# A change to a kernel

A Trainium2 kernel in raw Bass. Each change is traced through the code before it is run; then its result is given, and at the end why.

## The inputs

From the reference program:

~~~python
D_MODEL = 1024
BATCH = 1
SEQ = 512
DEPTH = 1
N_Q_HEADS = 8
N_KV_HEADS = 2
HEAD_DIM = 64
ATTN_WIDTH = N_Q_HEADS * HEAD_DIM
WINDOW = 128
BLOCK = 128
CONV_WIDTH = D_MODEL - ATTN_WIDTH
CONV_K = 3
QKV_COLS = (N_Q_HEADS + 2 * N_KV_HEADS) * HEAD_DIM
IN_COLS = QKV_COLS + 3 * CONV_WIDTH
N_EXPERTS = 32
TOP_K = 4
D_FF = D_MODEL
SWIGLU_ALPHA = 1.702
SWIGLU_LIMIT = 7.0
MOE_BLOCK = 128
EPS = 1e-5
kernel_name = "hymba_conv_swa_sink_alibi_moe"
_drawn_inputs = setup_inputs
def setup_inputs(seed: int = 0) -> dict:
    key = jax.random.key(seed)
    ks = jax.random.split(key, 16)
    f32 = jnp.float32
    nrm = lambda k, shape, scale: jax.random.normal(k, shape, f32) * scale
    return {
        'x': nrm(ks[0], (BATCH, SEQ, D_MODEL), 1.0),
        'g_mix': 1.0 + nrm(ks[1], (DEPTH, D_MODEL), 0.02),
        'w_in': nrm(ks[2], (DEPTH, D_MODEL, IN_COLS), D_MODEL ** -0.5),
        'conv_w': nrm(ks[3], (DEPTH, CONV_K, CONV_WIDTH), CONV_K ** -0.5),
        'sinks': nrm(ks[4], (DEPTH, N_Q_HEADS), 0.5),
        'g_attn_out': 1.0 + nrm(ks[5], (DEPTH, ATTN_WIDTH), 0.02),
        'g_conv_out': 1.0 + nrm(ks[6], (DEPTH, CONV_WIDTH), 0.02),
        'w_out': nrm(ks[7], (DEPTH, D_MODEL, D_MODEL), D_MODEL ** -0.5),
        'g_ffn': 1.0 + nrm(ks[8], (DEPTH, D_MODEL), 0.02),
        'w_router': nrm(ks[9], (DEPTH, D_MODEL, N_EXPERTS), D_MODEL ** -0.5),
        'b_router': nrm(ks[10], (DEPTH, N_EXPERTS), 0.01),
        'w1': nrm(ks[11], (DEPTH, N_EXPERTS, D_MODEL, 2 * D_FF), D_MODEL ** -0.5),
        'b1': nrm(ks[12], (DEPTH, N_EXPERTS, 2 * D_FF), 0.02),
        'w2': nrm(ks[13], (DEPTH, N_EXPERTS, D_FF, D_MODEL), D_FF ** -0.5),
        'b2': nrm(ks[14], (DEPTH, N_EXPERTS, D_MODEL), 0.02),
        'g_final': 1.0 + nrm(ks[15], (D_MODEL,), 0.02),
    }
def setup_inputs(seed=0):
    import zlib
    import numpy as np
    out = dict(_drawn_inputs(seed))
    spreads = {}
    factors = {'b1': 6.77, 'b2': 7.859, 'g_final': 2.865}
    for name, (base, spread) in spreads.items():
        noise = np.random.default_rng([zlib.crc32(name.encode()), seed]).standard_normal(out[name].shape)
        drawn = base * np.exp(spread * noise) if base else spread * noise
        out[name] = __import__('jax').numpy.asarray(drawn.astype(out[name].dtype))
    for name, factor in factors.items():
        out[name] = (out[name] * factor).astype(out[name].dtype)
    return out
~~~

## The kernel

This version passes the check below. Parts that the changes do not touch are left out, as marked.

~~~python
from contextlib import ExitStack
import concourse.bass as bass
from concourse import mybir
F32 = mybir.dt.float32
F32R = mybir.dt.float32r
BF16 = mybir.dt.bfloat16
I32 = mybir.dt.int32
U32 = mybir.dt.uint32
ALU = mybir.AluOpType
ACT = mybir.ActivationFunctionType
AX_X = mybir.AxisListType.X
P = 128
D = 1024
SEQ = 512
TB = SEQ // P
KT = D // P
# ... lines 17 to 24 left out
QKV_TILES = QKV // P
E = 32
TOPK = 4
FF = 1024
# ... lines 29 to 45 left out
LIST_BLOCKS = SEQ // P
LIST_RANKS = SEQ + P
MAX_OVERFLOW = 32
OVF_ROWS = MAX_OVERFLOW
KINDS = "BBSS" + "BBSBSBS" * 4
BIG = [kind == "B" for kind in KINDS]
N_BIG = sum(BIG)
HALF = P // 2
QUARTER = P // 4
MANY = HALF + QUARTER
PART = MANY * KT
HALVES, QUARTERS = range(2)
# ... lines 58 to 63 stand in the diff
W_OUT_EARLY = tuple(c for c in range(KT) if c not in W_OUT_LATE)
W_OUT_ORDER = (0, 1, 2, 3, 6, 7, 4, 5)
# ... lines 66 to 72 left out
def layer_kernel(nc, x, g_mix, w_in, conv_w, sinks, g_attn_out, g_conv_out, w_out,
                 g_ffn, w_router, b_router, w1, b1, w2, b2, g_final, out):
    ctx = ExitStack()
    with ctx:
        def sb(name, shape, dt=F32):
            return ctx.enter_context(nc.sbuf_tensor(name, shape, dt))
        def sb_r(name, shape, offset, dt=F32R):
            return nc.alloc_sbuf_tensor_at(name, shape, dt, offset=offset)
        def sem(name):
            return ctx.enter_context(nc.semaphore(name))
# ... lines 83 to 86 left out
        X = sb("X", [P, TB, D])
# ... lines 88 to 108 left out
        rowsT = sb_r("rowsT", [P, KT, MANY], work_at + 2 * PART * 4, F32)
# ... lines 110 to 113 left out
        iota_r = sb_r("iota_r", [P, P], work_at + 3 * PART * 4, F32)
        pick = sb_r("pick", [P, 2, TB, P], work_at + 3 * PART * 4 + P * 4, BF16)
# ... lines 116 to 119 left out
        bias_split = sb("bias_split", [3 * E, 2 * FF + D], BF16)
        expert_sel = sb("expert_sel", [3 * E, E], BF16)
        bias_sel = sb("bias_sel", [3 * E, 2, P], BF16)
        ident = sb("ident", [P, P])
        earlier = sb("earlier", [P, P], BF16)
        ones_bf = sb("ones_bf", [P, P], BF16)
        ones_col = sb("ones_col", [P, 1])
        upto = sb("upto", [E, E], BF16)
        ident_bf = sb("ident_bf", [E, 3, E], BF16)
        iota_e = sb("iota_e", [P, E])
        iota_o = sb("iota_o", [OVF_ROWS, 1])
        eps_col = sb("eps_col", [P, 1])
        table_use = sb("table_use", [P, 1])
# ... lines 133 to 138 stand in the diff
        sink_b = sb("sink_b", [P, HEADS])
        stat = sb("stat", [P, 80])
# ... lines 141 to 152 left out
        own_rank = sb("own_rank", [P, TB, 2])
        tok_value = sb("tok_value", [P, TB, 2], BF16)
        tok_static = sb("tok_static", [P, PICKED], I32)
# ... lines 156 to 161 left out
        slots = sb("slots", [P, LIST_BLOCKS + 1, E, 2], I32)
# ... lines 163 to 168 left out
        expert_no = sb("expert_no", [E, 1], BF16)
        sort_f = sb("sort_f", [E, 8])
        in_place = sb("in_place", [E, E], BF16)
        diag = sb("diag", [E, 2, E], BF16)
# ... lines 173 to 175 left out
        ovf_nb16 = sb("ovf_nb16", [E, OVF_ROWS], BF16)
        ovf_tab = sb("ovf_tab", [OVF_ROWS, OVF_W], I32)
        ovf_row = sb("ovf_row", [1, OVF_ROWS * OVF_W], I32)
        ps = ctx.enter_context(nc.psum_tensor("ps", [P, 8, 512], F32))
# ... lines 180 to 182 left out
        def weight_tile(m):
# ... lines 184 to 186 left out
            else:
                n, part = (m - QKV_TILES) // 3, (m - QKV_TILES) % 3
                c0 = (1, 2, 0)[part] * CW + n * P
                raw, low, at = w_conv_sb, w_lo_conv, ((n % 2) * 3 + part) * KT * P
# ... lines 191 to 193 left out
        bias_raw = ring1[0:3 * E, spare + HEADS * 2 * P:spare + HEADS * 2 * P + 2 * FF]
        w_qkv_sb = ring2[:, 0:KT * QKV].rearrange("p (k c) -> p k c", k=KT)
# ... lines 196 to 201 stand in the diff
        qT = mixer[:, 0:4 * SEQ].rearrange("p (a t) -> p a t", a=HEADS // 2)
        convT = mixer[:, 4 * SEQ:8 * SEQ].rearrange("p (c t) -> p c t", c=CT)
# ... lines 204 to 233 left out
        X_SUM, X_STD, X_R, A_STD, C_STD, H_SUM, H_STD, H_R, F_SUM, F_STD, F_R = range(0, 11 * TB, TB)
# ... lines 235 to 239 left out
        gains_in, small_in = sem("gains_in"), sem("small_in")
# ... lines 241 to 244 left out
        dve_step, act_step, pool_step = sem("dve_step"), sem("act_step"), sem("pool_step")
# ... lines 246 to 260 left out
        oproj_done, x2_half, std2_ready, h2_ready = sem("oproj_done"), sem("x2_half"), sem("std2_ready"), sem("h2_ready")
        h2_turned, h2_stored, tokens_ready = sem("h2_turned"), sem("h2_stored"), sem("tokens_ready")
# ... lines 263 to 268 stand in the diff
        slots_ready, sel_ready = sem("slots_ready"), sem("sel_ready")
        cur_copied, cur_ready = sem("cur_copied"), sem("cur_ready")
        rows_in, rows_cleared = sem("rows_in"), sem("rows_cleared")
        rows_turned, rows_ready = sem("rows_turned"), sem("rows_ready")
# ... lines 273 to 300 left out
        def last_in(r):
            return E * PER - 1 - (E * PER - 1 - r) % RING
# ... lines 303 to 309 stand in the diff
        def expert_blocks(run):
            for i in range(E):
# ... lines 312 to 323 left out
        def _(sp):
            with nc.allow_non_contiguous_dma(reason="small parameter columns"):
                for t in range(TB):
                    sp.dma_start(X[:, t, :], x[0, t * P:(t + 1) * P, :]).then_inc(x_in[t], 16)
# ... lines 328 to 340 left out
                for odd in range(2):
                    sp.dma_start(sink_b[:, odd * HEADS // 2:(odd + 1) * HEADS // 2],
                                 sinks[0].rearrange("(a b) -> b a", b=2)[odd].partition_broadcast(P)).then_inc(small_in, 16)
                sp.dma_start(g_attn[:, :], g_attn_out[0].rearrange("(c p) -> p c", p=P)).then_inc(small_in, 16)
                sp.dma_start(conv_wc[:, :, :], conv_w[0].rearrange("w (c p) -> p w c", p=P)).then_inc(small_in, 16)
                sp.dma_start(g_conv[:, :], g_conv_out[0].rearrange("(c p) -> p c", p=P)).then_inc(small_in, 16)
                sp.dma_start(gain_ffn[:, :], g_ffn[0].partition_broadcast(P)).then_inc(small_in, 16)
# ... lines 348 to 353 stand in the diff
                sp.dma_start(ring(r, 2).rearrange("p j n -> p (j n)"), src[:, k // 2, :]).then_inc(slot_in[r], 16)
            def load_w2(e, k, r):
                src = w2[0, e].rearrange("(s p j) n -> p s (j n)", p=P, j=2 * W2_K)
                sp.dma_start(ring(r, 2).rearrange("p j n -> p (j n)"), src[:, k // 2, :]).then_inc(slot_in[r], 16)
            def load_first(*slots):
                for n in slots:
                    e, k = divmod(n, KT)
                    load_w1(e, k, n)
# ... lines 362 to 368 left out
            for part, c in enumerate(W_OUT_LATE):
                sp.wait_ge(part_done, 3 * (CT - 1) + part + 1)
                load_w_out(c, wout_last if part else wout_late)
            for t in range(TB):
                sp.dma_start(X[:, t, :], x[0, t * P:(t + 1) * P, :]).then_inc(x_in[t], 16)
# ... lines 374 to 388 left out
            load_first(0, 2)
            sp.wait_ge(sums_done, 1)
            load_first(14)
# ... lines 392 to 400 stand in the diff
                load(i, i % 2)
            for k in range(0, W2_SLOTS, 2):
# ... lines 403 to 437 left out
        def _(pe):
            mm = pe.matmul
# ... lines 440 to 487 left out
            def scores_of(n, g):
                k0 = 0 if n else 1
# ... lines 490 to 514 left out
            def attend(n):
                k0 = 0 if n else 1
# ... lines 517 to 605 left out
            def group_sums():
                pe.wait_ge(osqs_ready, TB)
                pe.wait_ge(csqs_ready, 1)
                for half, src in enumerate((attn_sqs, conv_sq[:, 0, :])):
                    for t in range(TB):
                        ins = mm(ps[:, 4, half * TB + t:half * TB + t + 1], src[:, t * P:(t + 1) * P], ones_col[:, :],
                                 start=True, stop=True)
                ins.then_inc(sums_done, 1)
            def turn_h2(t):
# ... lines 615 to 617 left out
                elif t < TB - 1:
                    pe.wait_ge(h2T_a, t)
                    pe.wait_ge(h2T_b, t)
# ... lines 621 to 627 stand in the diff
                if t == 0:
                    pe.wait_ge(wrt_ready, 1)
                elif t == 1:
                    pe.wait_ge(x2_half, 2 * TB - 1)
                else:
                    pe.wait_ge(chosen_ready, t - 1)
                logits = ps[:, LOGIT_BANKS[t % 2], 0:E]
                for k in range(KT):
                    ins = mm(logits, xnT[:, k, t * P:(t + 1) * P], w_rt[:, k, :],
                             start=(k == 0), stop=(k == KT - 1))
                ins.then_inc(logits_done, 1)
            def rank(t):
                pe.wait_ge(chosen_ready, t + 1)
# ... lines 641 to 647 stand in the diff
                    ins = mm(own, ones_bf[:, :], chosen_cum[:, t, :], start=False, stop=True)
                ins.then_inc(rank_done, 1)
# ... lines 650 to 652 left out
            def w1_bias(big, parity):
                for b, at in ((B_GLU, 0), (B_LIN, FF)):
                    for half in range(2):
                        mm(ps[half * HALF:(half + 1) * HALF, b, :], bias_sel[:, parity, half * HALF:(half + 1) * HALF],
                           bias_split[:, at + half * 512:at + (half + 1) * 512], start=True, stop=False)
                for q in range(4 if big else 0):
                    mm(ps[q * QUARTER:(q + 1) * QUARTER, B_BOTH, :], bias_sel[:, parity, q * QUARTER:(q + 1) * QUARTER],
# ... lines 660 to 672 left out
            rank(0)
            rank(1)
# ... lines 675 to 708 stand in the diff
                                       gathered[0:MANY, k * P:(k + 1) * P], ident[0:MANY, 0:MANY])
                ins.then_inc(rows_turned, 1)
            def turn(src, big, done):
                for c in range(6 if big else 4):
                    ins = pe.transpose(ps[:, B_T + c // 4, c % 4 * P:(c % 4 + 1) * P], src[:, c * P:(c + 1) * P], ident[:, :])
                ins.then_inc(done, 1)
            def x_of_lines(k):
                return rowsT[:, k, 0:HALF], rowsT[:, k, HALF:MANY]
            def x_of_parts(k):
                return blockT[:, k % 4, k // 4 * HALF:(k // 4 + 1) * HALF], blockT[:, 4 + k % 2, k // 2 * QUARTER:(k // 2 + 1) * QUARTER]
            def turn_block(i):
                pe.wait_ge(rows_in, fetches(i))
                if i == 1:
                    pe.wait_ge(rows_ready, 2)
                elif i:
                    pe.wait_ge(actT_ready, 2 * (i - 1))
                if i < PICKED:
                    turn_lines()
                else:
                    turn(gathered, BIG[i], rows_turned)
            def turn_act_of(i):
                pe.wait_ge(actv_ready, i + 1)
                if i == E - 1:
                    pe.wait_ge(actT_ready, 2 * i)
# ... lines 733 to 743 stand in the diff
                            for half in range(2):
                                ins = mm(ps[half * HALF:(half + 1) * HALF, b, :], x_of(k)[0], ring(r)[:, 0, at + half * 512:at + (half + 1) * 512],
                                         start=False, stop=(k == KT - 1))
                                if b == B_LIN and not big:
                                    ins.then_inc(slot_used, 3)
                    for k in range(k0, k0 + GROUP if big else k0):
                        w = ring(slot(k)[0])[:, 0, :]
                        for q in range(4):
                            mm(ps[q * QUARTER:(q + 1) * QUARTER, B_BOTH, :], x_of(k)[1], quarter_cols(w, q),
                               start=False, stop=(k == KT - 1), tile_position=(0, q * QUARTER)).then_inc(slot_used, 1 + q // 2)
            def w2_product(big, parity, slot, bank):
                for half in range(2):
                    mm(ps[half * HALF:(half + 1) * HALF, bank, :], bias_sel[:, parity, half * HALF:(half + 1) * HALF],
                       bias_split[:, 2 * FF + half * 512:2 * FF + (half + 1) * 512], start=True, stop=False).then_inc(w2_begun, 1 if big else 3)
# ... lines 758 to 762 left out
                for at in range(0, len(steps), GROUP):
                    for s, j in steps[at:at + GROUP]:
# ... lines 765 to 767 left out
                        for half in range(2):
                            ins = mm(ps[half * HALF:(half + 1) * HALF, bank, :], actT[:, s % 2 * W2_K + j, s // 2 * HALF:(s // 2 + 1) * HALF],
                                     ring(r)[:, 0, j * D + half * 512:j * D + (half + 1) * 512], start=False, stop=((s, j) == steps[-1]))
                            if j == W2_K - 1 and not big:
                                ins.then_inc(slot_used, 3)
                    for s, j in steps[at:at + GROUP if big else at]:
                        for q in range(4):
                            ins = mm(ps[q * QUARTER:(q + 1) * QUARTER, bank + 1, 0:256], actT[:, 4 + j, s * QUARTER:(s + 1) * QUARTER],
                                     ring(slot(s)[0])[:, 0, j * D + q * 256:j * D + (q + 1) * 256], start=False, stop=((s, j) == steps[-1]),
                                     tile_position=(0, q * QUARTER))
# ... lines 778 to 784 stand in the diff
                                 start=(t == 0 and part == 0), stop=(t == TB - 1 and part == 1))
                ins.then_inc(tok_summed, 1)
            def first_product(i, parity):
                if i:
                    pe.wait_ge(cur_ready, i + 1)
                    pe.wait_ge(glu_ready, i)
# ... lines 791 to 799 stand in the diff
            def compute(i, parity):
                first_product(i, parity)
                if i < E - 1:
                    turn_block(i + 1)
                if i:
                    if i >= 2:
                        pe.wait_ge(y_ready, i - 1)
                    else:
# ... lines 808 to 814 stand in the diff
            def overflow(o, i):
                pe.wait_ge(rows_ovf, (o + 1) * 32)
                pe.wait_ge(y_ready, i)
                pe.wait_ge(actT_ready, i * 2)
                turn(gathered, True, rows_turned)
                pe.wait_ge(rows_ready, i * 2 + 2)
                pe.wait_ge(cur_ready, i + 1)
                def slot(c):
                    return c, slot_in[spare_slot(c)], (o + 1) * 16 + landed[spare_slot(c)]
                w1_bias(True, 0)
                w1_product(True, 0, slot, x_of_parts)
# ... lines 826 to 831 left out
        def _(dve):
# ... lines 833 to 865 left out
            def bias_rest(part):
                raw, at = bias_parts[part]
                cols = slice(at, at + raw.shape[1])
                dve.wait_ge(bias_hi, part + 1)
                v.tensor_tensor(bias_split[E:2 * E, cols], raw[E:2 * E, :], bias_split[E:2 * E, cols], ALU.subtract)
                v.tensor_tensor(raw[2 * E:3 * E, :], raw[2 * E:3 * E, :], bias_split[2 * E:3 * E, cols], ALU.subtract).then_inc(bias_res, 1)
            def bias_low(part):
                raw, at = bias_parts[part]
                cols = slice(at, at + raw.shape[1])
                dve.wait_ge(bias_mid, part + 1)
                v.tensor_tensor(bias_split[2 * E:3 * E, cols], raw[2 * E:3 * E, :], bias_split[2 * E:3 * E, cols], ALU.subtract).then_inc(biases_ready, 1)
# ... lines 877 to 921 left out
            def low_mix(t):
                dve.wait_ge(mix_hi, t + 1)
                rows = slice(t * P, (t + 1) * P)
# ... lines 925 to 931 stand in the diff
                s0 = k0 * P
# ... lines 933 to 969 left out
                for at in (1, 3):
# ... lines 971 to 974 left out
                    v.tensor_copy(probsT[:, 2 * c:2 * c + 2, k0:2, :],
                                  ps[:, 5, :].rearrange("p (h k t) -> p h k t", h=2, k=2)[:, :, k0:2, :]).then_inc(pT_dve, 1)
# ... lines 977 to 996 left out
            def second_norm(t):
                dve.wait_ge(std2_ready, t + 1)
                if t >= 2:
                    dve.wait_ge(h2_stored, 16 * t)
# ... lines 1001 to 1010 left out
            def select(t):
# ... lines 1012 to 1019 left out
                then(v.tensor_tensor(onehot[:, t, :, :], iota_e[:, :].unsqueeze(1).to_broadcast([P, TOPK, E]),
                                     top_e[:, t, :].unsqueeze(2).to_broadcast([P, TOPK, E]), ALU.is_equal))
                with nc.allow_low_precision(reason="sums of zeros and ones, at most 4"):
                    then(v.tensor_reduce(chosen[:, t, :], onehot[:, t, :, :].rearrange("p k e -> p e k"), AX_X, ALU.add))
                    v.tensor_tensor(chosen_cum[:, t + 1, :], chosen_cum[:, t, :], chosen[:, t, :], ALU.add).then_inc(chosen_ready, 1)
# ... lines 1025 to 1027 left out
                v.tensor_scalar(entry[:, t, :, 1:2].bitcast(F32), top_x[:, t, :].unsqueeze(2), rt_small[:, t, 2:3], None, ALU.mult).then_inc(entries_ready, 1)
            def place(first, end):
# ... lines 1030 to 1042 stand in the diff
            low_w_out(4)
            low_w_out(5)
# ... lines 1045 to 1060 left out
            place(0, 2)
            turned_h2(3)
            second_norm(3)
            select(2)
# ... lines 1065 to 1071 stand in the diff
            COUNT, KEY, RANK, PLACE, SMALL, MORE, BLOCKS = range(7)
            col = [sort_f[:, n:n + 1] for n in range(7)]
# ... lines 1074 to 1078 left out
            then(v.tensor_scalar(in_place[:, :], place_rank[:, :], col[RANK], None, ALU.is_equal))
            then(v.tensor_tensor(ovf_m[:, 2, :], in_place[:, :], iota_e[0:E, :], ALU.mult))
            then(v.tensor_reduce(col[PLACE], ovf_m[:, 2, :], AX_X, ALU.add))
            then(v.tensor_scalar(col[SMALL], col[RANK], float(N_BIG), None, ALU.is_ge))
            v.tensor_scalar(diag[:, 0, :], ident_bf[:, 0, :], col[PLACE], None, ALU.mult)
            then(v.tensor_scalar(diag[:, 1, :], ident_bf[:, 0, :], col[SMALL], None, ALU.mult))
            dve.sem_inc(sort_ready, 1)
# ... lines 1086 to 1091 left out
            v.tensor_copy(ovf_nb16[:, :], col[BLOCKS].to_broadcast([E, OVF_ROWS])).then_inc(nb_ready, 1)
            dve.wait_ge(order_done, 1)
# ... lines 1094 to 1097 left out
            dve.wait_ge(prefix_done, 1)
            then(v.tensor_copy(ovf_m[0:OVF_ROWS, 0:2, :].rearrange("p a e -> p (a e)"), ps[0:OVF_ROWS, 4, 6 * E:8 * E]))
            dve.sem_inc(ovf_ready, 1)
            def pick_third():
# ... lines 1102 to 1106 left out
                for t in range(TB):
                    v.tensor_scalar(pick[:, 0, t, :], iota_r[:, :], own_rank[:, t, 0:1], None, ALU.is_equal).then_inc(pick_ready, 1)
            def third_tokens():
                dve.wait_ge(tok_summed, 2)
                v.tensor_scalar(tok_static[:, PICKED - 1:PICKED], ps[:, 3, 0:1], 16384.0, None, ALU.add).then_inc(tok_ready, 1)
# ... lines 1112 to 1158 left out
            def clamped(i, big, used):
                dve.wait_ge(slot_used, used)
                v.tensor_scalar(width(glu_c, big), width(ps_glu, big), LIMIT, None, ALU.min).then_inc(glu_ready, 1)
# ... lines 1162 to 1181 left out
            def list_tokens():
                dve.wait_ge(slots_in, 16 * 6)
                v.tensor_scalar(slots[:, 2:4, :, 0:1], slots[:, 0:2, :, 0:1], 2, None, ALU.logical_shift_right).then_inc(tokens_ready, 1)
# ... lines 1185 to 1200 left out
            def add_row(k, t):
# ... lines 1202 to 1204 left out
                v.tensor_tensor(X[:, t, :], X[:, t, :], y_rows(k, t), ALU.add).then_inc(sum_ready, 1)
# ... lines 1206 to 1216 left out
            def last_norm(t):
                dve.wait_ge(fstd_ready, t + 1)
                v.reciprocal(stat[:, F_R + t:F_R + t + 1], stat[:, F_STD + t:F_STD + t + 1]).then_inc(dve_final, 1)
# ... lines 1220 to 1229 left out
        def _(act):
# ... lines 1231 to 1236 left out
            def row_std(src, junk, n, total, col, done):
                then(a.activation(junk, src, ACT.Square, accum_out=stat[:, total:total + 1]))
                a.activation(stat[:, col:col + 1], stat[:, total:total + 1], ACT.Sqrt, scale=1.0 / n, bias=eps_col[:, :]).then_inc(done, 1)
            def load_sqrt():
                a.activation(table_use[:, :], eps_col[:, :], ACT.Sqrt)
            def high_tile(m):
# ... lines 1243 to 1252 left out
                a.activation(high, raw, ACT.Copy).then_inc(tile_hi, 1)
            def high_xn(t):
                act.wait_ge(xn_turned, t + 1)
                for b in range(2):
                    a.activation(xnT_hi[:, 4 * b:4 * b + 4, t * P:(t + 1) * P], ps[:, 2 * t + b, :].rearrange("p (k t) -> p k t", k=4),
                                 ACT.Copy).then_inc(xn_hi, 1)
# ... lines 1259 to 1266 left out
            def bias_high(part):
                raw, at = bias_parts[part]
                act.wait_ge((bias1_in, bias2_in)[part], 48)
                a.activation(bias_split[:, at:at + raw.shape[1]], raw, ACT.Copy).then_inc(bias_hi, 1)
            def bias_middle(part):
                raw, at = bias_parts[part]
                act.wait_ge(bias_res, part + 1)
                a.activation(bias_split[2 * E:3 * E, at:at + raw.shape[1]], raw[2 * E:3 * E, :], ACT.Copy).then_inc(bias_mid, 1)
# ... lines 1275 to 1278 left out
            a.activation(qT[:, 0, :], ps[:, 5, :], ACT.Copy).then_inc(proj_act, 1)
# ... lines 1280 to 1287 left out
            a.activation(qT[:, 2, :], ps[:, 7, :], ACT.Copy).then_inc(proj_act, 1)
# ... lines 1289 to 1291 left out
            a.activation(c_gate, ps[:, 5, :], ACT.Copy).then_inc(vT_ready, 1)
# ... lines 1293 to 1296 left out
            a.activation(v_sb, ps[:, 6, :].rearrange("p (t d) -> p t d", t=TB), ACT.Copy).then_inc(proj_act, 1)
# ... lines 1298 to 1302 left out
            def high_w_out(order):
# ... lines 1304 to 1315 left out
                a.activation(w_out_hi[:, W_OUT_PLACES[c], :, :], w_out_sb[:, c, :, :], ACT.Copy).then_inc(wout_hi, 1)
            def high_mix(t):
# ... lines 1318 to 1321 left out
                a.activation(mixT_hi[:, CT:KT, rows], convT[:, :, rows], ACT.Copy).then_inc(mix_hi, 1)
            for n in range(TB):
                k0 = 0 if n else 1
# ... lines 1325 to 1338 left out
                a.activation(c_gate, ps[:, gate_bank(n), :], ACT.Copy).then_inc(c_ready, 1)
# ... lines 1340 to 1343 left out
                for at in (0, 2):
# ... lines 1345 to 1348 left out
                    a.activation(probsT[:, 2 * c:2 * c + 2, k0:2, :],
                                 ps[:, 4, :].rearrange("p (h k t) -> p h k t", h=2, k=2)[:, :, k0:2, :], ACT.Copy).then_inc(pT_act, 1)
# ... lines 1351 to 1361 left out
            a.activation(stat[:, A_STD:A_STD + 2 * TB], ps[:, 4, 0:2 * TB], ACT.Sqrt, scale=1.0 / CW, bias=eps_col[:, :]).then_inc(gstd_ready, 1)
            def turned_h2(t):
                act.wait_ge(h2_turned, t + 1)
                a.activation(xnT[:, 0:4, t * P:(t + 1) * P], ps[:, TURN_BANKS[t], :].rearrange("p (k t) -> p k t", k=4),
                             ACT.Copy).then_inc(h2T_a, 1)
# ... lines 1367 to 1373 left out
            def store_h2(t):
                act.wait_ge(h2_ready, 2 * (t + 1))
                act.dma_start(h2_tiles[t, :, :], normed[:, t % 2, :]).then_inc(h2_stored, 16)
# ... lines 1377 to 1391 left out
            def turned(out, big, done):
                a.activation(out[:, 0:4, :], ps[:, B_T, :].rearrange("p (c t) -> p c t", c=4), ACT.Copy).then_inc(done, 1 if big else 2)
                if big:
# ... lines 1395 to 1401 stand in the diff
                    turned(blockT, big, rows_ready)
            def turned_act(i, big):
                act.wait_ge(act_turned, i + 1)
                turned(actT, big, actT_ready)
            def sigmoid(i, big):
                act.wait_ge(glu_ready, i + 1)
                if not (isinstance(i, int) and i == 0):
                    act.wait_ge(actv_ready, i)
                a.activation(width(sig, big), width(glu_c, big), ACT.Sigmoid, scale=ALPHA).then_inc(sig_ready, 1)
            def gated(big, parity, bank, gates):
                if big:
                    a.activation(gated_y[:, parity, 512:768], ps[:, bank + 1, 0:256], ACT.Copy, scale=gates[:, QUARTERS, 1:2].bitcast(F32))
                a.activation(gated_y[:, parity, 0:512], ps[:, bank, :], ACT.Copy, scale=gates[:, HALVES, 1:2].bitcast(F32)).then_inc(y_ready, 1)
            def result(i, parity, bank):
# ... lines 1416 to 1418 left out
                elif i >= 2:
                    act.wait_ge(y_out[parity], scatters(parity, i - 2))
                gated(BIG[i], parity, bank, slots[:, 0:2, i, :])
            def evacuate(i, parity):
                if i >= 2:
                    result(i - 2, parity, B_Y)
                if i:
                    turned_act(i - 1, BIG[i - 1])
# ... lines 1427 to 1433 stand in the diff
            result(E - 2, 0, B_Y)
            result(E - 1, 1, B_GLU)
# ... lines 1436 to 1445 left out
            for t in range(TB):
                act.wait_ge(sum_ready, (TOPK - 1) * TB + t + 1)
                a.activation(y_rows(1, t), X[:, t, :], ACT.Square, accum_out=stat[:, F_SUM + t:F_SUM + t + 1]).then_inc(act_final, 1)
                act.wait_ge(act_final, t + 1)
                a.activation(stat[:, F_STD + t:F_STD + t + 1], stat[:, F_SUM + t:F_SUM + t + 1], ACT.Sqrt, scale=1.0 / D, bias=eps_col[:, :]).then_inc(fstd_ready, 1)
        @block.gpsimd
        def _(pool):
# ... lines 1453 to 1483 left out
            g.dma_start(list_dram.rearrange("(p r) w -> p (r w)", p=P), list_fill).then_inc(list_written, 16)
# ... lines 1485 to 1511 left out
            for i in range(E):
                rank = bigs(i) if BIG[i] else N_BIG + i - bigs(i)
# ... lines 1514 to 1516 left out
            def select(parity, place):
                g.tensor_copy(bias_sel[:, parity, :], expert_sel[:, place].to_broadcast([3 * E, P])).then_inc(cur_ready, 1)
# ... lines 1519 to 1532 left out
            g.iota(iota_r[:, 0:HALF].rearrange("p (a b) -> p a b", b=8), [[1, 8], [8, 8]], base=-1024, channel_multiplier=0, allow_small_or_imprecise_dtypes=True).then_inc(consts_ready, 1)
# ... lines 1534 to 1549 left out
            def fetch(i):
                if i < PICKED:
                    g.indirect_dma_start(gathered[0:MANY, :], None, h2_dram, bass.IndirectOffsetOnAxis(tok_static[0:MANY, i:i + 1], 0),
                                         bounds_check=last_token, oob_is_err=False).then_inc(rows_in, 16)
                else:
                    fetch_parts(slots[:, 2:4, i, :], BIG[i], rows_in)
            def scatter(i, parity):
                pool.wait_ge(y_ready, i + 1)
                g.indirect_dma_start(y_halves, bass.IndirectOffsetOnAxis(slots[:, HALVES, i, 0:1], 0), gated_y[:, parity, 0:512], None,
                                     bounds_check=last_half_row, oob_is_err=False).then_inc(y_out[parity], 16)
                if BIG[i]:
                    g.indirect_dma_start(y_quarters, bass.IndirectOffsetOnAxis(slots[:, QUARTERS, i, 0:1], 0), gated_y[:, parity, 512:768], None,
                                         bounds_check=last_quarter_row, oob_is_err=False).then_inc(y_out[parity], 16)
# ... lines 1563 to 1570 stand in the diff
            for t in range(TB):
                for k in range(TOPK):
                    g.indirect_dma_start(list_dram, bass.IndirectOffsetOnAxis(row_i[:, t, k:k + 1], 0), entry[:, t, k, :], None,
                                         bounds_check=LIST_RANKS * E - 1, oob_is_err=False).then_inc(list_written, 16)
            pool.wait_ge(tok_ready, 2)
            pool.wait_ge(rows_turned, 2)
            fetch(2)
            pool.wait_ge(list_written, 16 * (1 + TB * TOPK))
            in_sbuf = slots[:, :, :, :].rearrange("p b e w -> p b (e w)")
            for h in range(2):
                g.dma_start(in_sbuf[h * HALF:(h + 1) * HALF, HALVES, :], list_rows[0:HALF, :]).then_inc(slots_in, 16)
            for q in range(4):
                g.dma_start(in_sbuf[q * QUARTER:(q + 1) * QUARTER, QUARTERS, :], list_rows[HALF:MANY, :]).then_inc(slots_in, 16)
# ... lines 1584 to 1591 left out
            def move(i, parity):
                if i >= 2:
                    scatter(i - 2, parity)
                if 0 < i < E - 2:
                    pool.wait_ge(rows_turned, i + 2)
# ... lines 1597 to 1610 left out
            def overflow(o, i):
                base = pool.value_load(ovf_row[0:1, bass.ds(o * OVF_W + 1, 1)], min_val=0, max_val=LIST_RANKS - MANY)
                place = pool.value_load(ovf_row[0:1, bass.ds(o * OVF_W + 3, 1)], min_val=0, max_val=E - 1)
# ... lines 1614 to 1654 left out
~~~

## The check

Each version is built for the chip and then run in the instruction-level simulator with its race detector on. The run must end, and the outputs must be finite and agree with the reference within bounds. A version can fail by a data race, a semaphore race, a deadlock, NaN or inf, wrong values, a read of memory that it has not written, or a refusal by the build. The simulator fills memory that was never written with NaN and refuses most reads of bytes that still belong to an earlier tile. The race detector takes semaphore waits and drains, with what follows from them, as order. Queue order serves between TensorE's matmuls and transposes, except in the row-tile case below; on another engine it does not order a compute instruction's write after an earlier compute instruction's read, whatever the distance. It also counts as data races, when nothing orders them, two engines on one PSUM bank and 32-partition quadrant, reads included; two matmuls from different row tiles of one tiling mode into one bank and quadrant; and two Pool instructions in which different Q7 cores both read or both write the same 16 partitions, the cores being counted from each operand's start partition. A wait on an engine's compute instruction covers its earlier compute instructions. Most reads of SBUF or PSUM bytes last written under another tensor's name are refused, padding included.

## Change 1, to the kernel above

~~~diff
--- before.py
+++ after.py
@@ -58,6 +58,7 @@
 GROUP = 4
 STATIC = 2
 PICKED = 3
+PICK_BANKS = (6, 3)
 OVF_W = 4
 TURNS = (0, 2, 1, 3)
 W_OUT_LATE = (3, 4, 5)
@@ -133,6 +134,7 @@
         w_rt = sb("w_rt", [P, KT, E])
         b_rt = sb("b_rt", [P, E])
         gain_col = sb("gain_col", [P, KT])
+        gain_chunk = sb("gain_chunk", [P, KT])
         conv_wc = sb("conv_wc", [P, CONV_K, CT])
         g_conv = sb("g_conv", [P, CT])
         g_attn = sb("g_attn", [P, CT])
@@ -196,6 +198,10 @@
         w_out_sb = ring2[:, :].rearrange("p (c j n) -> p c j n", c=KT, j=2)
         w_out_lo = ring2_r[:, :].rearrange("p (c j n) -> p c j n", c=KT, j=2)
         w_out_hi = ring1_r[:, KT // 2 * SLOT:].rearrange("p (c j n) -> p c j n", c=KT, j=2)
+        def first_pick(t):
+            if t < 2:
+                return slots[:, :, :, :].rearrange("p b e w -> p (b e w)").bitcast(F32)[:, t * MANY:(t + 1) * MANY]
+            return w_rt[:, :, :].rearrange("p k e -> p (k e)")[:, (t - 2) * MANY:(t - 1) * MANY]
         cur_token = slots[:, LIST_BLOCKS, 0:2, 0:1]
         list_fill = slots[:, :, :, :].rearrange("p b e w -> p (b e w)")
         conv_sq = normed[:, :, :].rearrange("p a (c t) -> p (a c) t", c=2)
@@ -263,6 +269,7 @@
         h2T_a, h2T_b = sem("h2T_a"), sem("h2T_b")
         logits_done, wrt_ready, negtop_ready, gexp_ready = sem("logits_done"), sem("wrt_ready"), sem("negtop_ready"), sem("gexp_ready")
         chosen_ready, rank_done, entries_ready = sem("chosen_ready"), sem("rank_done"), sem("entries_ready")
+        first_pick_ready = sem("first_pick_ready")
         pick_ready, tok_summed, sort_ready, order_done, order_ready = sem("pick_ready"), sem("tok_summed"), sem("sort_ready"), sem("order_done"), sem("order_ready")
         counts_done, nb_ready, prefix_done, ovf_ready, ovf_in = sem("counts_done"), sem("nb_ready"), sem("prefix_done"), sem("ovf_ready"), sem("ovf_in")
         list_written, slots_in, tok_ready = sem("list_written"), sem("slots_in"), sem("tok_ready")
@@ -303,7 +310,7 @@
         def bigs(i):
             return sum(BIG[:i])
         def fetches(upto):
-            return 16 * sum(2 if BIG[i] and i >= STATIC else 1 for i in range(upto + 1))
+            return 16 * sum(2 if BIG[i] and i >= PICKED else 1 for i in range(1, upto + 1))
         def scatters(parity, upto):
             return 16 * sum(1 + BIG[i] for i in range(parity, upto + 1, 2))
         block = ctx.enter_context(nc.Block())
@@ -348,6 +355,8 @@
                 sp.dma_start(w_rt[:, :, :], w_router[0].rearrange("(k p) e -> p k e", p=P)).then_inc(small_in, 16)
                 sp.dma_start(b_rt[:, :], b_router[0].partition_broadcast(P)).then_inc(small_in, 16)
                 sp.dma_start(gain_col[:, :], g_ffn[0].rearrange("(k p) -> p k", p=P)).then_inc(small_in, 16)
+                sp.dma_start(gain_chunk[:, :].rearrange("p (s j) -> p s j", j=2),
+                             g_ffn[0].rearrange("(s p j) -> p s j", p=P, j=2)).then_inc(small_in, 16)
             ids = [0, 1]
             def load_w1(e, k, r):
                 src = w1[0, e].rearrange("(s p j) n -> p s (j n)", p=P, j=2)
@@ -392,9 +401,7 @@
             sp.wait_ge(oproj_done, TB)
             load_first(6, 8)
             sp.wait_ge(oproj_done, 2 * TB)
-            load_first(4, 10)
-            sp.wait_ge(rows_in, fetches(0))
-            load_first(12)
+            load_first(4, 10, 12)
             sp.wait_ge(logits_done, TB)
             load_w2(0, 0, w2_slot(0, 0))
             for i in range(2, E):
@@ -621,7 +628,7 @@
                 turn_rows(X[:, t, :], TURN_BANKS[t]).then_inc(h2_turned, 1)
             def keep_busy(count):
                 for _ in range(count):
-                    mm(ps[:, 3, :], bias_sel[:, 0, :], bias_split[:, 0:512], start=True, stop=True)
+                    mm(ps[:, 1, :], bias_sel[:, 0, :], bias_split[:, 0:512], start=True, stop=True)
             def router(t):
                 pe.wait_ge(h2T_a, t + 1)
                 pe.wait_ge(h2T_b, t + 1)
@@ -641,7 +648,7 @@
                 if t == 0:
                     pe.wait_ge(consts_ready, 2)
                 if t == 2:
-                    pe.wait_ge(pick_ready, 2 * t)
+                    pe.wait_ge(pick_ready, t)
                 own = ps[:, 7, t * E:(t + 1) * E]
                 ins = mm(own, earlier[:, :], chosen[:, t, :], start=True, stop=(t == 0))
                 if t:
@@ -675,34 +682,43 @@
             turn_h2(3)
             router(2)
             router(3)
+            def pick_rows(t, chunks=range(KT)):
+                pe.wait_ge(first_pick_ready, t + 1)
+                for k in chunks:
+                    by_chunk = X[:, t, :].rearrange("p (s q j) -> p s j q", j=2, q=P)
+                    ins = mm(ps[:, PICK_BANKS[k // 4], k % 4 * MANY:(k % 4 + 1) * MANY], by_chunk[:, k // 2, k % 2, :], first_pick(t),
+                             start=(t == 0 and k % 4 == 0), stop=(t == TB - 1 and k % 4 == 3))
+                return ins
+            pe.wait_ge(chosen_ready, 3)
+            pick_rows(0)
+            rank(2)
+            pick_rows(1)
+            rank(3)
             pe.wait_ge(biases_ready, 2)
             pe.wait_ge(cur_ready, 2)
-            keep_busy(2)
-            rank(2)
-            keep_busy(4)
-            rank(3)
-            keep_busy(3)
-            pe.wait_ge(pick_ready, 2 * TB)
-            for e in range(2):
-                for t in range(TB):
-                    for part in range(2):
-                        ins = mm(ps[:, 5, e:e + 1], pick[:, e, t, :], tok_value[:, t, part:part + 1],
-                                 start=(t == 0 and part == 0), stop=(t == TB - 1 and part == 1))
+            keep_busy(1)
+            pick_rows(2)
+            pick_rows(3).then_inc(rows_turned, 1)
+            pe.wait_ge(pick_ready, TB)
+            for t in range(TB):
+                for part in range(2):
+                    ins = mm(ps[:, 5, 1:2], pick[:, 1, t, :], tok_value[:, t, part:part + 1],
+                             start=(t == 0 and part == 0), stop=(t == TB - 1 and part == 1))
             ins.then_inc(tok_summed, 1)
             mm(ps[0:E, 4, 0:1], chosen_cum[:, TB, :], ones_bf[:, 0:1], start=True, stop=True)
             mm(ps[0:E, 4, E:2 * E], ones_bf[:, 0:E], chosen_cum[:, TB, :], start=True, stop=True).then_inc(counts_done, 1)
             pe.wait_ge(biases_ready, 2)
             pe.wait_ge(cur_ready, 1)
             w1_bias(BIG[0], 0)
-            keep_busy(8)
-            pe.wait_ge(sort_ready, 1)
-            mm(ps[0:1, 5, 2 * E:3 * E], expert_no[:, :], in_place[:, :], start=True, stop=True)
-            mm(ps[0:3 * E, 5, 3 * E:4 * E], ident_bf[:, :, :].rearrange("e s f -> e (s f)"), in_place[:, :], start=True, stop=True)
-            mm(ps[:, 5, 4 * E:6 * E], ones_bf[0:E, :], diag[:, :, :].rearrange("e s f -> e (s f)"), start=True, stop=True).then_inc(order_done, 1)
-            keep_busy(5)
-            pe.wait_ge(nb_ready, 1)
-            mm(ps[0:OVF_ROWS, 4, 6 * E:7 * E], ovf_nb16[:, :], upto[:, :], start=True, stop=True)
-            mm(ps[0:OVF_ROWS, 4, 7 * E:8 * E], ovf_nb16[:, :], ident_bf[:, 0, :], start=True, stop=True).then_inc(prefix_done, 1)
+            def order_sums():
+                pe.wait_ge(sort_ready, 1)
+                mm(ps[0:1, 5, 2 * E:3 * E], expert_no[:, :], in_place[:, :], start=True, stop=True)
+                mm(ps[0:3 * E, 5, 3 * E:4 * E], ident_bf[:, :, :].rearrange("e s f -> e (s f)"), in_place[:, :], start=True, stop=True)
+                mm(ps[:, 5, 4 * E:6 * E], ones_bf[0:E, :], diag[:, :, :].rearrange("e s f -> e (s f)"), start=True, stop=True).then_inc(order_done, 1)
+            def overflow_sums():
+                pe.wait_ge(nb_ready, 1)
+                mm(ps[0:OVF_ROWS, 4, 6 * E:7 * E], ovf_nb16[:, :], upto[:, :], start=True, stop=True)
+                mm(ps[0:OVF_ROWS, 4, 7 * E:8 * E], ovf_nb16[:, :], ident_bf[:, 0, :], start=True, stop=True).then_inc(prefix_done, 1)
             def turn_lines():
                 for k in range(KT):
                     ins = pe.transpose(ps[:, B_T + k // 4, k % 4 * MANY:(k % 4 + 1) * MANY],
@@ -733,11 +749,11 @@
                 else:
                     pe.wait_ge(rows_ready, 2 * (i + 2))
                 turn(act_v, BIG[i], act_turned)
-            def w1_product(big, parity, slot, x_of, amid=None):
+            def w1_product(big, parity, slot, x_of, amid={}):
                 for k0 in range(0, KT, GROUP):
-                    if k0 and amid:
-                        amid()
                     for k in range(k0, k0 + GROUP):
+                        if k in amid:
+                            amid[k]()
                         r, done, value = slot(k)
                         pe.wait_ge(done, value)
                         for b, at in ((B_GLU, 0), (B_LIN, FF)):
@@ -778,7 +794,7 @@
                             if j == W2_K - 1:
                                 ins.then_inc(slot_used, 1 + q // 2)
             def third_sums():
-                pe.wait_ge(pick_ready, 3 * TB)
+                pe.wait_ge(pick_ready, 2 * TB)
                 for t in range(TB):
                     for part in range(2):
                         ins = mm(ps[:, 3, 0:1], pick[:, 0, t, :], tok_value[:, t, part:part + 1],
@@ -791,9 +807,14 @@
                     pe.wait_ge(lin_ready, i)
                     w1_bias(BIG[i], parity)
                 pe.wait_ge(rows_ready, 2 * (i + 1))
+                amid = {}
+                if i == 0:
+                    amid = {1: order_sums, 3: overflow_sums, GROUP: third_sums}
+                elif i == 1:
+                    amid = {GROUP: lambda: turn_act_of(0)}
                 w1_product(BIG[i], parity, lambda k: (w1_slot(i, k) % RING, *arrived[w1_slot(i, k)]),
                            x_of_lines if i < PICKED else x_of_parts,
-                           amid=(third_sums, lambda: turn_act_of(0))[i] if i < 2 else None)
+                           amid)
             def second_product(i, parity, bank):
                 pe.wait_ge(actT_ready, 2 * (i + 1))
                 w2_product(BIG[i], parity, lambda k: (w2_slot(i, k) % RING, *arrived[w2_slot(i, k)]), bank)
@@ -808,7 +829,6 @@
                         pe.wait_ge(ovf_ready, 1)
                     second_product(i - 1, 1 - parity, B_Y)
                     turn_act_of(i)
-            turn_block(0)
             expert_blocks(compute)
             pe.wait_ge(lin_ready, E)
             second_product(E - 1, 1, B_GLU)
@@ -925,7 +945,7 @@
                 v.tensor_tensor(attnT_lo[:, :, rows], attnT[:, :, rows], mixT_hi[:, 0:CT, rows].bitcast(F32), ALU.subtract)
                 v.tensor_tensor(convT_lo[:, :, rows], convT[:, :, rows], mixT_hi[:, CT:KT, rows].bitcast(F32), ALU.subtract).then_inc(mix_lo, 1)
             dve.wait_ge(alibi_ready, 1)
-            dve.wait_ge(small_in, 16 * 9)
+            dve.wait_ge(small_in, 16 * 10)
             v.tensor_tensor(w_rt[:, :, :], w_rt[:, :, :], gain_col[:, :].unsqueeze(2).to_broadcast([P, KT, E]), ALU.mult).then_inc(wrt_ready, 1)
             for n in range(TB):
                 k0 = 0 if n else 1
@@ -1030,13 +1050,16 @@
                 dve.wait_ge(rank_done, end)
                 if first == 0:
                     dve.wait_ge(consts_ready, 3)
+                    dve.wait_ge(list_written, 16)
                 tiles = slice(first, end)
                 then(v.scalar_tensor_tensor(out=own_rank[:, tiles, :], in0=chosen[:, tiles, 0:2], scalar=-1024.0,
                                             in1=ps[:, 7, 0:TB * E].rearrange("p (t e) -> p t e", t=TB)[:, tiles, 0:2],
                                             op0=ALU.mult, op1=ALU.add))
                 for t in range(first, end):
-                    for e in range(2):
-                        v.tensor_scalar(pick[:, e, t, :], iota_r[:, :], own_rank[:, t, e:e + 1], None, ALU.is_equal).then_inc(pick_ready, 1)
+                    v.tensor_scalar(first_pick(t), iota_r[:, 0:MANY], own_rank[:, t, 0:1], stat[:, H_R + t:H_R + t + 1],
+                                    ALU.is_equal, ALU.mult).then_inc(first_pick_ready, 1)
+                for t in range(first, end):
+                    v.tensor_scalar(pick[:, 1, t, :], iota_r[:, :], own_rank[:, t, 1:2], None, ALU.is_equal).then_inc(pick_ready, 1)
             residual(0, 0)
             residual(1, 0)
             low_mix(3)
@@ -1065,7 +1088,7 @@
             select(3)
             place(2, 4)
             dve.wait_ge(tok_summed, 1)
-            v.tensor_scalar(tok_static[:, 0:STATIC], ps[:, 5, 0:STATIC], 16384.0, None, ALU.add).then_inc(tok_ready, 1)
+            v.tensor_scalar(tok_static[:, 1:STATIC], ps[:, 5, 1:STATIC], 16384.0, None, ALU.add).then_inc(tok_ready, 1)
             then(v.tensor_copy(ranks[:, :, :].rearrange("p t e -> p (t e)"), ps[:, 7, 0:TB * E]))
             for t in range(TB):
                 gates(t)
@@ -1395,7 +1418,13 @@
                     a.activation(out[:, 4:6, :], ps[:, B_T + 1, 0:2 * P].rearrange("p (c t) -> p c t", c=2), ACT.Copy).then_inc(done, 1)
             def turned_rows(i, big):
                 act.wait_ge(rows_turned, i + 1)
-                if isinstance(i, int) and i < PICKED:
+                if isinstance(i, int) and i == 0:
+                    for k in range(KT):
+                        ins = a.activation(rowsT[:, k, :], ps[:, PICK_BANKS[k // 4], k % 4 * MANY:(k % 4 + 1) * MANY], ACT.Copy,
+                                           scale=gain_chunk[:, k:k + 1])
+                        if k % 4 == 3:
+                            ins.then_inc(rows_ready, 1)
+                elif isinstance(i, int) and i < PICKED:
                     for b in range(2):
                         a.activation(rowsT[:, 4 * b:4 * b + 4, :], ps[:, B_T + b, 0:4 * MANY].rearrange("p (k t) -> p k t", k=4), ACT.Copy).then_inc(rows_ready, 1)
                 else:
@@ -1427,7 +1456,7 @@
                 if i < E - 1:
                     turned_rows(i + 1, BIG[i + 1])
                 sigmoid(i, BIG[i])
-            act.wait_ge(h2_stored, 16 * TB)
+            act.wait_ge(small_in, 16 * 10)
             turned_rows(0, BIG[0])
             expert_blocks(evacuate)
             turned_act(E - 1, BIG[E - 1])
@@ -1563,8 +1592,6 @@
             pool.wait_ge(h2_stored, 16 * TB)
             pool.wait_ge(rows_cleared, 1)
             pool.wait_ge(tok_ready, 1)
-            fetch(0)
-            pool.wait_ge(rows_turned, 1)
             fetch(1)
             pool.wait_ge(list_written, 16)
             pool.wait_ge(entries_ready, TB + 1)
~~~

### Trace

1. The hunks in order.
 - Constants: `PICK_BANKS = (6, 3)`.
 - New SBUF `gain_chunk [P, 8]`.
 - `first_pick(t)`: t 0 and 1 are columns 0:96 and 96:192 of `slots` as F32; t 2 and 3 are the same columns of `w_rt`.
 - New semaphore `first_pick_ready`.
 - `fetches` starts at block 1 and counts two from `PICKED`.
 - SP: a tenth `small_in` DMA; slot 12 loads without the `rows_in` wait.
 - PE: `keep_busy` moves from bank 3 to 1; `rank(2)` waits `pick_ready` 2; `pick_rows` into banks 6 and 3; token sums for expert 1 only; order and overflow sums become functions called inside `w1_product(0)`; `third_sums` waits 8; `turn_block(0)` goes.
 - DVE: `small_in` 160; `place` waits `list_written` 16 and writes `first_pick`; `tok_static` column 1 only.
 - ACT: `turned_rows(0)` reads the pick banks scaled by `gain_chunk`; the `h2_stored` wait becomes `small_in` 160.
 - Pool: `fetch(0)` and its `rows_turned` 1 wait go.

2. Does the product give the rows in w1's order? `by_chunk` maps feature s*256 + q*2 + j to `[s, j, q]`. For k = 5 the stationary operand is s = 2, j = 1, so output partition q is feature 512 + 2q + 1. w1 is read as `"(s p j) n -> p s (j n)"`, the same row. `gain_chunk` uses `(s p j)` with column 2s + j = k. The moving operand is [128 tokens, 96], so the output is [128, 96], and `rowsT[:, k, :]` is [128, 96]. The numbers agree.

3. Is the value right? A chosen token has `own_rank` = rank - 1024, and `iota_r` starts at base -1024. The match is multiplied by `stat[:, H_R + t]`, so each column sums one token's X times its reciprocal. The gain follows on ACT. Unused columns become zero, and ranks past 95 are absent from the first 96 columns, as with `tok_static[0:MANY]`. Both pointer scalars are F32, as the Trainium skill's VectorE page requires of a pair sharing one dtype. `v.tensor_scalar` with two ops is a legal form.

4. Accumulation in a bank: only t = 0, k = 0 sets `start` in bank 6, and k = 4 in bank 3. The other six column ranges find clear bits and overwrite at t = 0, then add for t = 1 to 3. The Trainium skill's PSUM page gives this idiom for disjoint columns. The last column ends at 384, below 512. Between the parts PE writes bank 7 (`rank`) and bank 1 (`keep_busy`), so no other `start` clears 6 or 3.

5. Can `slots` be overwritten while the fill DMA still reads it? `list_fill` is its source and adds 16 to `list_written`; `place(0, 2)` waits 16. The next increments need entry scatters behind `entries_ready`, whose writers run after `place`, so no other increment meets that wait. Closed. In the other direction, the list DMAs into `slots` come after `pool.wait_ge(rows_turned, 2)`; value 1 is on the last `pick_rows(3)` matmul, later than every read of `first_pick`. Closed. Columns 0:192 stop short of block 4, which starts at 256.

6. `w_rt` is written in `place(2, 4)` after `rank_done` 4. `rank(3)` is issued after `router(3)`, and TensorE matmuls complete in order, so the router's reads are finished. 192 columns fit in 256. PE then waits `first_pick_ready` 3 and 4.

7. Do the rank loops close? `place(0, 2)` gives `first_pick_ready` 2, then `pick_ready` 2. `rank(2)` waits 2, which follows the DVE read of bank 7. `pick_rows(0)` and `(1)` need 1 and 2. `rank(3)` leads to `rank_done` 4, then `place(2, 4)` gives 4 and 4. PE's `pick_ready` TB = 4 is met, and `third_sums` waits 8 = 4 + 4 from the third pick. No cycle.

8. Bank 3 and 6 readers at `pick_rows(0)`: `router(3)` waited `h2T_a` and `h2T_b` 4, so the turned reads are over. The logits of t = 2 are covered by `chosen_ready` 3. The logits of t = 3 may still be read, in `LOGIT_BANKS[1]`, which is left out. Bank 3 is not it: the earlier `keep_busy` wrote bank 3 there without a chosen wait. Bank 6 cannot be settled from printed lines; the explicit wait for 3 fits `LOGIT_BANKS[0]` being the shared bank.

9. Bank 1 under `keep_busy(1)`: it follows `rank(3)`, which waited `chosen_ready` 4, so every logits, turn and residual read is past. The following `w1_bias` is on the same queue. Its operands have `biases_ready` 2 and `cur_ready` 2.

10. After the pick: ACT waits `rows_turned` 1 and reads banks 6 and 3, raising `rows_ready` to 2 at k = 3 and 7. PE meanwhile writes banks 5, 4 and the w1 banks. `third_sums` writes bank 3 only after `rows_ready` 2. `turn_block(1)` waits `rows_ready` 2 too. Closed.

11. Moved sums: at k = 1 PE waits `sort_ready`, at k = 3 `nb_ready`, at k = 4 the third pick. DVE gives `sort_ready` and `nb_ready`, then waits `order_done` and `prefix_done`. Neither of the first two needs a later PE instruction than k = 0. `tok_summed` 1 and `counts_done` are issued before. The w1 slots 0 to 14 arrive after `oproj_done` with no wait on Pool. No cycle. The second product of block 0 still follows `ovf_ready`, and bank 7's `ranks` copy precedes `sort_ready`, hence `turn_block(1)`.

12. `rows_in`: `fetch(1)` gives 16 = `fetches(1)`; `fetch(2)` gives 32. Block 4 is the first large one past `PICKED` and gives two, matching `fetch_parts`. `fetch(1)` writes `gathered` after `rows_cleared`, and nothing else reads it before `turn_block(1)`. `tok_static` column 0 is no longer read.

13. `small_in`: nine DMAs become ten (two sinks, then eight), and both printed waits are 160. `gain_chunk` is fully written before ACT reads it. The gated code uses the same pointer scale with Copy.

14. Removed order: ACT's `h2_stored` wait was already implied by `fetch(0)`; now `rowsT` and `glu_c` may be written before the h2 stores finish. Is either over `normed`? `pick`, next to `rowsT` in the work area, is written before `second_norm(3)`, which speaks against such an overlap. The placement lines are left out. Slot 12 likewise loads earlier; its former tenant is not printed, and `oproj_done` 8 ends the projection's reads. The `logits_done` wait still guards the next load.

15. Weighing: no printed line fails. The riskiest access is `first_pick` in `slots`, closed by `dve.wait_ge(list_written, 16)` and `pool.wait_ge(rows_turned, 2)`. What remains is a possible race through left-out placements, slot 12 or bank 6. The forecast is a pass.

Verdict before the run: it passes the check (chance of passing: 75 in 100).

### Result

The version passed the check.

## Why change 1 passed

A near version failed with a data race:

~~~text
PsumBankConflict: PSUM bank conflict (core 0): DVE READ(ps) and the earlier PE WRITE(ps) both use PSUM bank 7, partitions 0-31, and nothing orders them: the earlier instruction is PE instruction #892 and engine DVE is only synchronized with PE instructions through #882.
Prior Instruction I-2658 :  PE Matmult out=[dt.float32@ps_set+3680:[[4096, 128], [1, 32]]] in=[dt.bfloat16@chosen_cum_set+96:[[160, 128], [1, 32]], dt.bfloat16@ones_bf_set:[[128, 128], [1, 128]]] start_tensor_calc=False stop_tensor_calc=True tile_size=(128, 128) tile_position=(0, 0)  update:S[rank_done]++1
[cut]
~~~

From that version to this one:

~~~diff
--- before.py
+++ after.py
@@ -1087,6 +1087,5 @@
             select(2)
             select(3)
-            place(2, 3)
-            place(3, 4)
+            place(2, 4)
             dve.wait_ge(tok_summed, 1)
             v.tensor_scalar(tok_static[:, 1:STATIC], ps[:, 5, 1:STATIC], 16384.0, None, ALU.add).then_inc(tok_ready, 1)
~~~

The tightest place is PSUM bank 7. `rank` writes it at `own = ps[:, 7, t * E:(t + 1) * E]`, and `place` reads it for `own_rank`. `rank(2)` waits `pick_ready` 2, so it follows the first read. `rank(3)` has no such wait. What protects it is `place(2, 4)`, which waits `rank_done` 4 before its only read, when all the rank matmuls are complete.

The near version called `place(2, 3)` then `place(3, 4)`. The first waits only `rank_done` 3, then reads columns of bank 7 while `rank(3)` may be writing others. The message names that writer: offset 3680 = 7*512 + 96, with 96 = 3*32, and `chosen_cum_set+96`, updating `rank_done`. DVE was synchronized through #882; #883 to #892 are ten PE instructions, which fits eight of `pick_rows(1)` plus two of `rank(3)`, so #882 is likely the end of `rank(2)`. The DVE reader is unnamed, likely the `own_rank` instruction of `place(2, 3)`.

The rule is in the message and in the Trainium skill's PSUM page: two engines may not touch one bank and quadrant at once, even at disjoint columns.

The trace in hindsight. The forecast was right. Step 7 decided it: it orders both of `place`'s bank 7 reads, through `pick_ready` 2 and "`rank(3)` leads to `rank_done` 4, then `place(2, 4)`". It argued this as a deadlock check, and step 15 named `slots` as the riskiest access, not bank 7. Step 11 is loose: slots 0, 2 and 14 are issued before the printed `oproj_done` waits, which leaves its conclusion standing. Steps 8, 10, 11 and 14 rest partly on left-out lines: `LOGIT_BANKS`, the w1 banks and `B_T`, the work-area placement and slot 12's earlier tenant. The pass settles in the simulator that bank 6 and the earlier load of slot 12 raise no race there; the chip was not run.

To carry over. When a consumer that reads a shared PSUM bank is split or merged, or producer calls move around it, check that each read waits for the last write to that bank and quadrant issued before the producer next waits on the reader, not just for its own columns.
